# A change to a kernel

A Trainium2 kernel in Tile for eight cores. Each change is traced through the code before it is run; then its result is given, and at the end why.

## The reference

~~~python
import jax, jax.numpy as jnp
from jax import lax
import numpy as np
D_MODEL = 1024
BATCH = 1
SEQ = 256
DEPTH = 2
N_A_LAYERS = DEPTH // 2
N_B_LAYERS = DEPTH - N_A_LAYERS
D_FF = 2816
D_RNN = 1344
N_LRU_BLOCKS = 16
LRU_BLOCK = D_RNN // N_LRU_BLOCKS
CONV_WIDTH = 4
LRU_C = 8.0
N_HEADS = 16
HEAD_DIM = 64
D_ATTN = N_HEADS * HEAD_DIM
Q_BLOCK = 128
EPS = 1e-6
kernel_name = "yoco_rglru_forgetting_attention_macaron"
def rms_norm(x, g):
    xf = x.astype(jnp.float32)
    y = xf * lax.rsqrt(jnp.mean(xf * xf, axis=-1, keepdims=True) + EPS)
    return (y * g.astype(jnp.float32)).astype(x.dtype)
def swiglu(x, w_gate, w_up, w_down):
    return (jax.nn.silu(x @ w_gate) * (x @ w_up)) @ w_down
def causal_depthwise_conv(x, w, b):
    S = x.shape[1]
    xp = jnp.pad(x, ((0, 0), (CONV_WIDTH - 1, 0), (0, 0)))
    y = b
    for k in range(CONV_WIDTH):
        y = y + xp[:, k:k + S] * w[k]
    return y
def rg_lru(x, w_a, b_a, w_x, b_x, lam):
    Bn, S, _ = x.shape
    xb = x.reshape(Bn, S, N_LRU_BLOCKS, LRU_BLOCK)
    r = jax.nn.sigmoid(jnp.einsum('bsnc,ncd->bsnd', xb, w_a).reshape(Bn, S, D_RNN) + b_a)
    i = jax.nn.sigmoid(jnp.einsum('bsnc,ncd->bsnd', xb, w_x).reshape(Bn, S, D_RNN) + b_x)
    log_a = -LRU_C * r.astype(jnp.float32) * jax.nn.softplus(-lam.astype(jnp.float32))
    a = jnp.exp(log_a)
    u = jnp.sqrt(-jnp.expm1(2.0 * log_a)) * (i * x).astype(jnp.float32)
    def combine(c1, c2):
        a1, b1 = c1
        a2, b2 = c2
        return a1 * a2, a2 * b1 + b2
    _, h = lax.associative_scan(combine, (a, u), axis=1)
    return h.astype(x.dtype)
def recurrent_block(x, w_in, conv_w, conv_b, w_a, b_a, w_x, b_x, lam, w_out):
    gx = x @ w_in
    gate, rec = gx[..., :D_RNN], gx[..., D_RNN:]
    rec = causal_depthwise_conv(rec, conv_w, conv_b)
    rec = rg_lru(rec, w_a, b_a, w_x, b_x, lam)
    return (jax.nn.gelu(gate) * rec) @ w_out
def shared_kv(h, g, w_kv, w_f, b_f):
    Bn, S, _ = h.shape
    hn = rms_norm(h, g)
    kv = (hn @ w_kv).reshape(Bn, S, 2, N_HEADS, HEAD_DIM)
    k = kv[:, :, 0].transpose(0, 2, 1, 3)
    v = kv[:, :, 1].transpose(0, 2, 1, 3)
    log_f = jax.nn.log_sigmoid((hn @ w_f + b_f).astype(jnp.float32))
    c = jnp.cumsum(log_f, axis=1).transpose(0, 2, 1)
    return k, v, c
def forgetting_attention(xq, w_q, w_o, k, v, c):
    Bn, S, _ = xq.shape
    q = (xq @ w_q).reshape(Bn, S, N_HEADS, HEAD_DIM).transpose(0, 2, 1, 3) * (HEAD_DIM ** -0.5)
    outs = []
    for blk in range(S // Q_BLOCK):
        q0 = blk * Q_BLOCK
        end = q0 + Q_BLOCK
        logits = jnp.einsum('bhqd,bhkd->bhqk', q[:, :, q0:end], k[:, :, :end]).astype(jnp.float32)
        logits = logits + c[:, :, q0:end, None] - c[:, :, None, :end]
        qpos = q0 + jnp.arange(Q_BLOCK)
        kpos = jnp.arange(end)
        logits = jnp.where(kpos[None, :] <= qpos[:, None], logits, -jnp.inf)
        p = jax.nn.softmax(logits, axis=-1).astype(v.dtype)
        outs.append(jnp.einsum('bhqk,bhkd->bhqd', p, v[:, :, :end]))
    o = jnp.concatenate(outs, axis=2).transpose(0, 2, 1, 3).reshape(Bn, S, D_ATTN)
    return o @ w_o
def setup_float32(seed: int = 0) -> dict:
    key = jax.random.key(0)
    ks = iter(jax.random.split(key, 40))
    f32 = jnp.float32
    def nrm(shape, fan_in):
        return jax.random.normal(next(ks), shape, f32) * (fan_in ** -0.5)
    def gain(shape):
        return 1.0 + 0.05 * jax.random.normal(next(ks), shape, f32)
    def small(shape):
        return 0.02 * jax.random.normal(next(ks), shape, f32)
    L, NA, NB = DEPTH, N_A_LAYERS, N_B_LAYERS
    x = jax.random.normal(next(ks), (BATCH, SEQ, D_MODEL), f32)
    u = jax.random.uniform(next(ks), (NA, D_RNN), f32, minval=0.9, maxval=0.999)
    a0 = u ** (1.0 / LRU_C)
    rg_lambda = jnp.log(a0) - jnp.log1p(-a0)
    return {
        "x": x,
        "ffn1_pre_g": gain((L, D_MODEL)),
        "ffn1_w_gate": nrm((L, D_MODEL, D_FF), D_MODEL),
        "ffn1_w_up": nrm((L, D_MODEL, D_FF), D_MODEL),
        "ffn1_w_down": nrm((L, D_FF, D_MODEL), D_FF),
        "ffn1_post_g": gain((L, D_MODEL)),
        "mix_pre_g": gain((L, D_MODEL)),
        "mix_post_g": gain((L, D_MODEL)),
        "ffn2_pre_g": gain((L, D_MODEL)),
        "ffn2_w_gate": nrm((L, D_MODEL, D_FF), D_MODEL),
        "ffn2_w_up": nrm((L, D_MODEL, D_FF), D_MODEL),
        "ffn2_w_down": nrm((L, D_FF, D_MODEL), D_FF),
        "ffn2_post_g": gain((L, D_MODEL)),
        "rg_w_in": nrm((NA, D_MODEL, 2 * D_RNN), D_MODEL),
        "rg_conv_w": nrm((NA, CONV_WIDTH, D_RNN), CONV_WIDTH),
        "rg_conv_b": small((NA, D_RNN)),
        "rg_w_a": nrm((NA, N_LRU_BLOCKS, LRU_BLOCK, LRU_BLOCK), LRU_BLOCK),
        "rg_b_a": small((NA, D_RNN)),
        "rg_w_x": nrm((NA, N_LRU_BLOCKS, LRU_BLOCK, LRU_BLOCK), LRU_BLOCK),
        "rg_b_x": small((NA, D_RNN)),
        "rg_lambda": rg_lambda,
        "rg_w_out": nrm((NA, D_RNN, D_MODEL), D_RNN),
        "kv_norm_g": gain((D_MODEL,)),
        "w_kv": nrm((D_MODEL, 2 * D_ATTN), D_MODEL),
        "w_fgate": nrm((D_MODEL, N_HEADS), D_MODEL),
        "b_fgate": jax.random.uniform(next(ks), (N_HEADS,), f32, minval=1.0, maxval=4.0),
        "attn_w_q": nrm((NB, D_MODEL, D_ATTN), D_MODEL),
        "attn_w_o": nrm((NB, D_ATTN, D_MODEL), D_ATTN),
    }
def reference_float32(x, ffn1_pre_g, ffn1_w_gate, ffn1_w_up, ffn1_w_down, ffn1_post_g,
              mix_pre_g, mix_post_g,
              ffn2_pre_g, ffn2_w_gate, ffn2_w_up, ffn2_w_down, ffn2_post_g,
              rg_w_in, rg_conv_w, rg_conv_b, rg_w_a, rg_b_a, rg_w_x, rg_b_x, rg_lambda, rg_w_out,
              kv_norm_g, w_kv, w_fgate, b_fgate, attn_w_q, attn_w_o):
    h = x
    k = v = c = None
    for layer in range(DEPTH):
        if layer == N_A_LAYERS:
            k, v, c = shared_kv(h, kv_norm_g, w_kv, w_fgate, b_fgate)
        f = swiglu(rms_norm(h, ffn1_pre_g[layer]), ffn1_w_gate[layer], ffn1_w_up[layer], ffn1_w_down[layer])
        h = h + 0.5 * rms_norm(f, ffn1_post_g[layer])
        hn = rms_norm(h, mix_pre_g[layer])
        if layer < N_A_LAYERS:
            j = layer
            m = recurrent_block(hn, rg_w_in[j], rg_conv_w[j], rg_conv_b[j], rg_w_a[j], rg_b_a[j],
                                rg_w_x[j], rg_b_x[j], rg_lambda[j], rg_w_out[j])
        else:
            j = layer - N_A_LAYERS
            m = forgetting_attention(hn, attn_w_q[j], attn_w_o[j], k, v, c)
        h = h + rms_norm(m, mix_post_g[layer])
        f = swiglu(rms_norm(h, ffn2_pre_g[layer]), ffn2_w_gate[layer], ffn2_w_up[layer], ffn2_w_down[layer])
        h = h + 0.5 * rms_norm(f, ffn2_post_g[layer])
    return h
_drawn_inputs = setup_float32
def setup_float32(seed=0):
    import zlib
    import numpy as np
    out = dict(_drawn_inputs(seed))
    spreads = {}
    factors = {'rg_b_a': 8.0, 'rg_b_x': 8.0}
    for name, (base, spread) in spreads.items():
        noise = np.random.default_rng([zlib.crc32(name.encode()), seed]).standard_normal(out[name].shape)
        drawn = base * np.exp(spread * noise) if base else spread * noise
        out[name] = __import__('jax').numpy.asarray(drawn.astype(out[name].dtype))
    for name, factor in factors.items():
        out[name] = (out[name] * factor).astype(out[name].dtype)
    return out
def setup_inputs():
    return {k: jnp.asarray(v).astype(jnp.bfloat16) for k, v in setup_float32(0).items()}
def reference(**inputs):
    out = reference_float32(**{k: v.astype(jnp.float32) for k, v in inputs.items()})
    return jax.tree.map(lambda v: v.astype(jnp.bfloat16), out)
~~~

## The kernel

This version passes the check below. Parts that the changes do not touch are left out, as marked.

~~~python
import ml_dtypes
import numpy as np
from concourse import mybir
import concourse.bass as bass
from concourse.masks import make_identity
BF = mybir.dt.bfloat16
F32 = mybir.dt.float32
I32 = mybir.dt.int32
ALU = mybir.AluOpType
AF = mybir.ActivationFunctionType
AX = mybir.AxisListType
NCORE = 8
SEQ = 256
D = 1024
KD = D // 128
FF = 2816 // NCORE
FT = [0, 128, 224]
RN = 1344
RC = RN // NCORE
LB = 84
NCH = 4
T = SEQ // NCH
TO = T // NCORE
EPS = 1e-6
RM = 1597163007.0
RK = 0.41845249106775806
RS = -3.192782686806177
RC0 = 4.582501825809571
ALLG = [list(range(8))]
SYNC = mybir.DependencyInfo(mybir.DependencyClass.Sync, mybir.DependencyReason.DATA)
def input_shard_spec():
    A = ("core_a", "core_b", "hbm")
# ... lines 33 to 52 left out
def kernel(tc, ins, outs):
    nc = tc.nc
    out = outs[0]
    with (
        tc.sbuf_pool(name="w", bufs=1) as wp,
        tc.sbuf_pool(name="s", bufs=2) as sp,
        tc.sbuf_pool(name="r", bufs=1) as rp,
        tc.psum_pool(name="pm", bufs=5) as pm,
        tc.psum_pool(name="psm", bufs=3) as psm,
    ):
        K = Kernel(tc, ins, out, wp, sp, rp, pm, psm)
        K.build()
class Kernel:
    def __init__(self, tc, ins, out, wp, sp, rp, pm, psm):
        self.tc, self.nc, self.ins, self.out = tc, tc.nc, ins, out
        self.wp, self.sp, self.rp, self.pm, self.psm = wp, sp, rp, pm, psm
    def mm(self):
        return self.pm.tile([128, 512], F32, name="mm")
    def small(self, n):
        return self.psm.tile([128, 512], F32, name="sm")
    def dma(self, out, in_):
        inst = self.nc.sync.dma_start(out=out, in_=in_)
        if self.gate is not None:
            self.tc.add_manual_dep(inst.ins, self.gate.ins.name, SYNC, reason="pace the loads")
        return inst
    def ffn_tiles(self, name, l):
        wp = self.wp
        n = "f2b" if (name, l) == ("ffn2", 1) else name
        W = [wp.tile([128, KD, FF], BF, name=f"{n}g"), wp.tile([128, KD, FF], BF, name=f"{n}u"),
             wp.tile([128, 3, D], BF, name=f"{n}d")]
        self.nc.gpsimd.memset(W[2][0:32, 2], 0.0)
        return W
    def ffn_pieces(self, name, l, W, n=2):
# ... lines 86 to 90 left out
        ps = []
# ... lines 92 to 96 left out
        return ps
    def pump(self, n, gate):
        self.gate = gate
        for _ in range(n):
            if self.pieces:
                self.pieces.pop(0)()
        self.gate = None
    def build(self):
        nc, tc, ins, wp, sp = self.nc, self.tc, self.ins, self.wp, self.sp
        self.gate = None
        nc.scalar.add_instruction(mybir.InstLoadActFuncSet(act_func_set_id=6, name=nc.get_next_instruction_name()))
        self.ident = wp.tile([128, 128], BF, name="ident")
        make_identity(nc, self.ident[:])
        xs = wp.tile([128, 2, D], BF, name="xs")
        xv = ins["x"][0].rearrange("(a p) d -> p a d", p=128)
        gB = wp.tile([128, D], BF, name="gB")
# ... lines 113 to 115 left out
        crow = wp.tile([8, RC], BF, name="crow")
# ... lines 117 to 126 left out
        NG = 16
        grow = wp.tile([NG, D], BF, name="grow")
        nc.gpsimd.memset(grow[:], 0.0)
        bf2 = wp.tile([33, 1], BF, name="bf2")
        nc.gpsimd.memset(bf2[:], 0.0)
        self.onesD = wp.tile([128, 128], BF, name="onesD")
        nc.vector.memset(self.onesD[:], 1.0 / D)
        hi = float(np.float32(EPS / KD).astype(ml_dtypes.bfloat16))
        self.ones2 = wp.tile([2, 128], BF, name="ones2")
        nc.vector.memset(self.ones2[:], 1.0)
        self.epsr = wp.tile([2, 3 * KD * TO], BF, name="epsr")
# ... lines 138 to 147 left out
        xo = wp.tile([NCH * TO, D], BF, name="xo")
# ... lines 149 to 151 left out
        win = wp.tile([128, KD, 384], BF, name="win")
        nc.gpsimd.memset(win[:, :, 2 * RC:], 0.0)
        wv_ = ins["rg_w_in"][0].rearrange("(k p) (h f) -> p k h f", p=128, h=2)
        wa = wp.tile([97, 2, 128], BF, name="wa")
        wx = wp.tile([97, 2, 128], BF, name="wx")
        dg = wp.tile([97, 4, 2, 128], BF, name="dg")
# ... lines 158 to 160 left out
        wout = wp.tile([LB, 2, D], BF, name="wout")
        def rgsmall():
            for t_, nm, bn in ((wa, "rg_w_a", "rg_b_a"), (wx, "rg_w_x", "rg_b_x")):
                self.dma(t_[0:LB, :, 0:LB], ins[nm][0].rearrange("n c d -> c n d"))
                self.dma(t_[96:97, :, 0:LB], ins[bn][:, :].rearrange("o (n c) -> o n c", n=2))
            self.dma(dg[96:97, 0, :, 0:LB], ins["rg_conv_b"][:, :].rearrange("o (n c) -> o n c", n=2))
        rgp = [lambda h=h: self.dma(win[:, :, h * RC:h * RC + RC], wv_[:, :, h, bass.ds(pid * RC, RC)]) for h in (1, 0)]
        rgp += [rgsmall, lambda: self.dma(wout[:], ins["rg_w_out"][0].rearrange("(n c) d -> c n d", n=2))]
        wkv = wp.tile([128, KD, 2, 128], BF, name="wkv")
        kvv = ins["w_kv"][:, :].rearrange("(k p) (h f) -> p k h f", p=128, h=2)
        wf2 = wp.tile([128, KD, 2], BF, name="wf2")
        wf = wp.tile([128, KD, 33], BF, name="wf")
        nc.gpsimd.memset(wf[:], 0.0)
        wq = wp.tile([128, KD, 128], BF, name="wq")
        wo = wp.tile([128, D], BF, name="wo")
        def fgate():
            self.dma(wf2[:], ins["w_fgate"][:, :].rearrange("(k p) f -> p k f", p=128))
            self.dma(bf2[0:1, :], ins["b_fgate"][0:1].unsqueeze(0))
            self.dma(bf2[32:33, :], ins["b_fgate"][1:2].unsqueeze(0))
            nc.gpsimd.tensor_copy(out=wf[:, :, 0:1], in_=wf2[:, :, 0:1])
            nc.gpsimd.tensor_copy(out=wf[:, :, 32:33], in_=wf2[:, :, 1:2])
            nc.gpsimd.tensor_copy(out=self.bfc[:], in_=bf2[:])
        self.mask = wp.tile([128, 128], BF, name="mask")
# ... lines 184 to 194 left out
        NS = len(stages)
# ... lines 196 to 198 left out
        for s in range(NS):
            for c in range(NCH):
                self.rx[s, c] = wp.tile([128, NCORE, KD, TO], BF, name=f"rx{s}_{c}")
                shared.append(self.rx[s, c][:])
                if s < NS - 1:
                    self.ev[s, c] = wp.tile([128, NCORE, KD, TO], BF, name=f"ev{s}_{c}")
                    shared.append(self.ev[s, c][:])
        self.evr = {}
        for s in range(NS - 1):
            if stages[s + 1] == "ffn":
                for c in range(NCH):
                    self.evr[s, c] = wp.tile([128, NCORE, TO], F32, name=f"evr{s}_{c}")
                    shared.append(self.evr[s, c][:])
        for c in range(NCH):
            self.ev["kv", c] = wp.tile([128, NCORE, KD, TO], BF, name=f"evkv_{c}")
            shared.append(self.ev["kv", c][:])
        self.og = [wp.tile([T, D], BF, name=f"og{c}") for c in range(NCH)]
# ... lines 216 to 219 left out
        self.gpre = [("mix_pre_g", 0), ("ffn2_pre_g", 0), ("ffn1_pre_g", 1), ("mix_pre_g", 1), ("ffn2_pre_g", 1), None]
        E = mybir.EngineType
        with tc.collective(replica_groups=ALLG, shared_outs=shared, sems=len(shared)) as cc:
            self.cc = cc
            self.semi = 0
            N = NS * NCH
            def body(i):
                s, c = divmod(i, NCH)
                if s == 0:
                    rhs = lambda k: self.xnT[:, k, c * T:(c + 1) * T]
                else:
                    rhs = lambda k: self.ev[s - 1, c][:, :, k, :]
                return getattr(self, stages[s])(s, c, Ws[s] if stages[s] == "ffn" else None, rhs)
# ... lines 233 to 243 left out
    def startup(self, xs, gB, crow):
        nc, wp, sp = self.nc, self.wp, self.sp
        self.xnT = wp.tile([128, KD, SEQ], BF, name="xnT")
        ss = wp.tile([128, 2], F32, name="ss0")
        rs = wp.tile([128, 2], F32, name="rs0")
        xg = wp.tile([128, 2, D], BF, name="xg")
        for i in range(2):
            junk = self.rp.tile([128, D], BF, name="junk")
            nc.scalar.activation(junk[:], xs[:, i], AF.Square, scale=1.0 / 32.0, accum_out=ss[:, i:i + 1])
        cT = self.cT = wp.tile([LB, 2, 8], F32, name="cT")
        ps = self.psm.tile([128, 2, 8], BF, name="sm")
# ... lines 255 to 258 left out
        warm = self.warm = wp.tile([1, 2], F32, name="warm")
        nc.vector.memset(warm[:], 0.0)
        nc.scalar.activation(warm[:], warm[:], AF.Tanh)
        for i in range(2):
            nc.vector.tensor_scalar(out=ss[:, i:i + 1], in0=ss[:, i:i + 1], scalar1=EPS, scalar2=None, op0=ALU.add)
            ops = self.rsqrt_ops(rs[:, i:i + 1], ss[:, i:i + 1], [128, 1], f"x{i}")
            ops[0]()
            nc.vector.tensor_tensor(out=xg[:, i], in0=xs[:, i], in1=gB[:], op=ALU.mult)
            for op in ops[1:]:
                op()
            dgl = wp.tile([128, 128], BF, name=f"dgl{i}")
            nc.vector.tensor_scalar(out=dgl[:], in0=self.ident[:], scalar1=rs[:, i:i + 1], scalar2=RK, op0=ALU.mult, op1=ALU.mult)
            for hf in range(2):
                ps = self.pm.tile([128, 4, 128], F32, name="mm")
                for k in range(4):
                    kk = hf * 4 + k
                    nc.tensor.matmul(ps[:, k, :], lhsT=xg[:, i, kk * 128:(kk + 1) * 128], rhs=dgl[:], start=True, stop=True)
                dst = self.xnT[:, hf * 4:hf * 4 + 4, i * 128:(i + 1) * 128]
                if hf == 0:
                    nc.scalar.copy(out=dst, in_=ps[:])
                else:
                    nc.vector.tensor_copy(out=dst, in_=ps[:])
        self.rec = wp.tile([97, 2, SEQ + 3], BF, name="rec")
        self.xc = wp.tile([97, 2, SEQ], BF, name="xc")
        self.hs = wp.tile([LB, 2, SEQ], F32, name="hs")
        self.kaug = wp.tile([97, 2, SEQ], BF, name="kaug")
        self.qaug = wp.tile([97, 2, SEQ], BF, name="qaug")
        self.ones33 = wp.tile([33, SEQ], F32, name="ones33")
        self.v = wp.tile([T, NCH, 128], BF, name="v")
        self.z = wp.tile([33, SEQ], F32, name="z")
        self.bfc = wp.tile([33, 1], F32, name="bfc")
        for t_ in (self.rec, self.xc, self.kaug, self.qaug):
            nc.gpsimd.memset(t_[:], 0.0)
        for o in (self.rec[96:97], self.xc[96:97], self.qaug[64:65], self.qaug[96:97], self.ones33[:]):
            nc.gpsimd.memset(o, 1.0)
    def startup2(self, grow, xo):
        nc, wp, sp = self.nc, self.wp, self.sp
        NO = NCH * TO
        self.h = [wp.tile([128, KD, TO], F32, name=f"h{c}") for c in range(NCH)]
        ps = self.psm.tile([128, KD, NO], BF, name="sm")
        for k in range(KD):
            nc.tensor.transpose(ps[:, k, :], xo[:, k * 128:(k + 1) * 128], self.ident[:NO, :NO])
        for c in range(NCH):
            nc.vector.tensor_copy(out=self.h[c][:], in_=ps[:, :, c * TO:(c + 1) * TO])
        gT = wp.tile([128, KD, 16], F32, name="gT")
        ps = self.psm.tile([128, KD, 16], BF, name="sm")
        for k in range(KD):
            nc.tensor.transpose(ps[:, k, :], grow[:, k * 128:(k + 1) * 128], self.ident[:16, :16])
        nc.vector.tensor_scalar(out=gT[:], in0=ps[:], scalar1=RK, scalar2=None, op0=ALU.mult)
        for nm in ("ffn1_post_g", "ffn2_post_g"):
            i = self.gidx[nm]
# ... lines 310 to 315 left out
    def lam(self, crow):
# ... lines 317 to 319 left out
        sp_ = wp.tile([LB, 2], F32, name="spl")
        e_ = wp.tile([LB, 2], F32, name="spe")
# ... lines 322 to 324 left out
        nc.vector.tensor_scalar(out=sp_[:], in0=lam, scalar1=-1.0, scalar2=0.0, op0=ALU.mult, op1=ALU.max)
        nc.vector.tensor_tensor(out=sp_[:], in0=sp_[:], in1=e_[:], op=ALU.add)
        self.m4 = wp.tile([LB, 3, 2], F32, name="m4")
        for i, f in enumerate((-4.0, -8.0, 4.0)):
            nc.vector.tensor_scalar(out=self.m4[:, i], in0=sp_[:], scalar1=f, scalar2=None, op0=ALU.mult)
    def next_sem(self):
        self.semi += 1
        return self.cc.sems[self.semi - 1]
    def a2a(self, dst, src):
        sem = self.next_sem()
        inc = self.cc.remote_dma_broadcast_einops(dst[:].rearrange("p r d t -> p r (d t)"), src[:].rearrange("p s d t -> p s (d t)"),
                                                  remote_sem=sem, rearrange="R p S f -> S p R f")
        self.cc.wait_inc(sem, inc, acquire=[dst[:]])
    def gather(self, dst, src):
        sem = self.next_sem()
        inc = self.cc.remote_dma_broadcast_einops(dst[:].rearrange("p r d t -> p r (d t)"), src[:].rearrange("p d t -> p (d t)"),
                                                  remote_sem=sem, repeat="R p f -> S p R f")
        self.cc.wait_inc(sem, inc, acquire=[dst[:]])
    def step(self, new, old, first, second):
        nc, sp = self.nc, self.sp
        run = lambda g, ph: g[ph]() if g is not None and ph in g else None
        kind = self.kind(new)
        isrg = self.isrg = self.kind(old) == "rg"
        run(old, "old_pre")
        if kind == "rg":
            run(new, "A1")
            run(new, "A1b")
            run(new, "A2")
        elif kind == "ffn":
            run(new, "pre")
        if second is not None and second["gpre"] is None:
            self.finish(second["c"], second["hb"])
            second = None
        if first is not None:
            self.post_sum(first)
        if kind == "ffn":
            run(new, "A1")
        run(old, "tr")
        ops = []
        live = [p for p in (second, first) if p is not None]
        if first is not None:
            ops.append(lambda: nc.vector.tensor_tensor(out=first["fg"][:], in0=first["psf"][:], in1=self.gcol(first["gpost"]), op=ALU.mult))
        if second is not None:
            ops += self.post_gain(second)
        side = run(old, "early") or []
        if kind == "rg":
            run_ops = side
            for k, op in enumerate(run_ops):
                op()
                if k in (0, 2, 3) and len(ops) > (1 if first is not None else 0):
                    ops.pop()()
            side = []
            run(old, "mid")
            ops[:0] = run(new, "la")
        if live:
            nst = len(live)
            ps = self.psm.tile([128, nst, KD, TO], F32, name="sm")
            r = sp.tile([128, nst, TO], F32, name=f"rstd{nst}")
            ms = sp.tile([128, nst, TO], F32, name=f"ms{nst}")
            nc.tensor.matmul(ps[:], lhsT=self.ones2[:], rhs=self.epsr[:, :nst * KD * TO], start=True, stop=False, skip_group_check=True)
            for q, p in enumerate(live):
                nc.tensor.matmul(ps[:, q], lhsT=self.onesD[:], rhs=p["sq"][:], start=False, stop=True, skip_group_check=True)
                p["r1"] = r[:, q]
                p["r"] = r[:, q].unsqueeze(1).to_broadcast([128, KD, TO])
            ops.append(lambda: nc.vector.tensor_reduce(out=ms[:], in_=ps[:].rearrange("p q d t -> p q t d"), axis=AX.X, op=ALU.add))
            ops += self.rsqrt_ops(r[:], ms[:], [128, nst, TO], f"rq{nst}")
        run(old, "mid0")
        if kind == "att":
            run(new, "pre")
        if kind != "rg" and not isrg:
            run(old, "mid")
        for op in side[:2]:
            op()
        side = side[2:]
        nfill = len(ops) - 4
        more = (run(new, "chain") or []) + (run(old, "fill") or [])
        for k, op in enumerate(ops):
            op()
            if side:
                side.pop(0)()
            elif more and k >= nfill:
                more.pop(0)()
        for op in side + more:
            op()
        run(old, "filled")
        if second is not None:
            self.post_send(second)
        run(new, "sc")
        if first is not None:
            self.post_h(first)
        if kind != "rg":
            run(new, "A2")
        if kind != "rg" and isrg:
            run(old, "mid")
        if first is not None and first["gpre"] is not None:
            first["sq"] = sp.tile([128, KD, TO], BF, name="sq2")
            nc.scalar.activation(first["sq"][:], self.h[first["c"]][:], AF.Square)
        run(new, "A2d")
    def kind(self, g):
        return None if g is None else g["kind"]
    def rsqrt(self, y, x, shape, tag="rq"):
        for op in self.rsqrt_ops(y, x, shape, tag):
            op()
    def rsqrt_ops(self, y, x, shape, tag):
        nc, sp = self.nc, self.sp
        y0 = sp.tile(shape, F32, name=f"{tag}y")[:]
        e = sp.tile(shape, F32, name=f"{tag}e")[:]
        v = nc.vector
        return [
            lambda: v.tensor_scalar(out=y0.bitcast(I32), in0=x.bitcast(I32), scalar1=-0.5, scalar2=RM, op0=ALU.mult, op1=ALU.add),
            lambda: v.tensor_tensor(out=e, in0=y0, in1=y0, op=ALU.mult),
            lambda: v.tensor_tensor(out=e, in0=e, in1=x, op=ALU.mult),
            lambda: v.scalar_tensor_tensor(out=e, in0=e, scalar=RS, in1=e, op0=ALU.add, op1=ALU.mult),
            lambda: v.scalar_tensor_tensor(out=y, in0=e, scalar=RC0, in1=y0, op0=ALU.add, op1=ALU.mult),
        ]
    def gcol(self, g):
        return self.gT[:, :, self.gidx[g[0]] + g[1]].unsqueeze(2).to_broadcast([128, KD, TO])
    def new_post(self, s, c):
        return dict(s=s, c=c, gpost=self.gpost[s], gpre=self.gpre[s])
    def post_sum(self, p):
        nc, sp = self.nc, self.sp
        psf = p["psf"] = self.psm.tile([128, KD, TO], F32, name="sm")
        rx = self.rx[p["s"], p["c"]]
        for r in range(NCORE):
            nc.tensor.matmul(psf[:], lhsT=self.ident[:], rhs=rx[:, r], start=(r == 0), stop=(r == NCORE - 1))
        p["sq"] = sp.tile([128, KD, TO], BF, name="sq")
        nc.scalar.activation(p["sq"][:], psf[:], AF.Square)
        p["fg"] = sp.tile([128, KD, TO], F32, name="fg")
    def post_h(self, p):
        nc, sp = self.nc, self.sp
        h = self.h[p["c"]]
        fg = p["fg"]
        nc.vector.tensor_tensor(out=fg[:], in0=fg[:], in1=p["r"], op=ALU.mult)
        if p["gpre"] is None:
            p["hb"] = sp.tile([128, KD, TO], BF, name="hb")
            nc.vector.tensor_tensor(out=p["hb"][:], in0=h[:], in1=fg[:], op=ALU.add)
            return
        m = nc.vector.tensor_tensor(out=h[:], in0=h[:], in1=fg[:], op=ALU.add)
        if (p["s"], p["c"]) in self.evr:
            hn = sp.tile([128, KD, TO], BF, name="hn")
            m = nc.vector.tensor_tensor(out=hn[:], in0=h[:], in1=self.gcol(p["gpre"]), op=ALU.mult)
            self.gather(self.ev[p["s"], p["c"]], hn)
        if not self.isrg:
            self.pump(2, m)
    def post_gain(self, p):
        nc, sp = self.nc, self.sp
        h = self.h[p["c"]]
        ops = []
        if (p["s"], p["c"]) not in self.evr:
            p["hg"] = sp.tile([128, KD, TO], F32, name="hg")
            ops.append(lambda: nc.vector.tensor_tensor(out=p["hg"][:], in0=h[:], in1=self.gcol(p["gpre"]), op=ALU.mult))
        if p["s"] == 2:
            p["hk"] = sp.tile([128, KD, TO], F32, name="hk")
            gk = self.gT[:, :, 12].unsqueeze(2).to_broadcast([128, KD, TO])
            ops.append(lambda: nc.vector.tensor_tensor(out=p["hk"][:], in0=h[:], in1=gk, op=ALU.mult))
        return ops
    def post_send(self, p):
        nc, sp = self.nc, self.sp
        s, c = p["s"], p["c"]
        if (s, c) in self.evr:
            sem = self.next_sem()
            dst = self.evr[s, c]
            inc = self.cc.remote_dma_broadcast_einops(dst[:], p["r1"], remote_sem=sem, repeat="R p f -> S p R f")
            self.cc.wait_inc(sem, inc, acquire=[dst[:]])
        else:
            hn = sp.tile([128, KD, TO], BF, name="hn")
            nc.vector.tensor_tensor(out=hn[:], in0=p["hg"][:], in1=p["r"], op=ALU.mult)
            self.gather(self.ev[s, c], hn)
        if s == 2:
            hkn = sp.tile([128, KD, TO], BF, name="hkn")
            nc.vector.tensor_tensor(out=hkn[:], in0=p["hk"][:], in1=p["r"], op=ALU.mult)
            self.gather(self.ev["kv", c], hkn)
    def down(self, s, c, kt):
        nc, sp = self.nc, self.sp
        fs = sp.tile([128, NCORE, KD, TO], BF, name="fs")
        fv = fs[:].rearrange("p s d t -> p d s t")
        per = min(4, 512 // T)
        for b in range(KD // per):
            ps = self.pm.tile([128, per, T], F32, name="mm")
            for j in range(per):
                dt = b * per + j
                for i, (w, r) in enumerate(kt):
                    nc.tensor.matmul(ps[:, j], lhsT=w(dt), rhs=r, start=(i == 0), stop=(i == len(kt) - 1))
            m = nc.scalar.copy(out=fv[:, b * per:(b + 1) * per], in_=ps[:].rearrange("p d (s t) -> p d s t", s=NCORE))
        if s == 1:
            self.pump(2, m)
        self.a2a(self.rx[s, c], fs)
    def proj(self, tiles, rhs, halves=2):
        nc = self.nc
        n = KD // halves
        seen = set()
        for hf in range(halves):
            for bank, o, w in tiles:
                for k in range(hf * n, (hf + 1) * n):
                    st = bank not in seen
                    seen.add(bank)
                    m = nc.tensor.matmul(o, lhsT=w(k), rhs=rhs(k), start=st, stop=(k == KD - 1), skip_group_check=True)
        return m
    def ffn(self, s, c, W, rhs):
        nc, sp = self.nc, self.sp
        L = {}
        n = KD // 2
        def up(hf, which=(0, 1)):
            wg, wu, wd = W
            if "pg" not in L:
                L["pg"] = self.pm.tile([128, 3, T], F32, name="mm")
                L["pu"] = self.pm.tile([128, 3, T], F32, name="mm")
            for o, w in [((L["pg"], wg), (L["pu"], wu))[q] for q in which]:
                for j, f in enumerate(FT):
                    for k in range(hf * n, hf * n + n):
                        m = nc.tensor.matmul(o[:, j], lhsT=w[:, k, f:f + 128], rhs=rhs(k), start=(k == 0 and j == 0), stop=(k == KD - 1), skip_group_check=True)
            return m
        def a2():
            up(1)
            if s == 3:
                self.kv(c, L)
        def a2d():
            th = sp.tile([128, 3, T], BF, name="th")
            ac = L["ac"] = sp.tile([128, 3, T], BF, name="ac")
            cs = sp.tile([128, 3, T], BF, name="cs")
            if s == 0:
                nc.scalar.activation(th[:], L["pg"][:], AF.Tanh, scale=0.5)
                nc.vector.scalar_tensor_tensor(out=cs[:], in0=th[:], scalar=1.0, in1=L["pg"][:], op0=ALU.add, op1=ALU.mult)
                nc.vector.scalar_tensor_tensor(out=ac[:], in0=cs[:], scalar=0.5, in1=L["pu"][:], op0=ALU.mult, op1=ALU.mult)
            else:
                r2 = self.evr[s - 1, c][:].rearrange("p r t -> p (r t)").unsqueeze(1).to_broadcast([128, 3, T])
                gr = sp.tile([128, 3, T], F32, name="gr")
                nc.vector.tensor_tensor(out=gr[:], in0=L["pg"][:], in1=r2, op=ALU.mult)
                nc.scalar.activation(th[:], gr[:], AF.Tanh, scale=0.5)
                ur = sp.tile([128, 3, T], F32, name="ur")
                nc.vector.tensor_tensor(out=ur[:], in0=L["pu"][:], in1=r2, op=ALU.mult)
                nc.vector.scalar_tensor_tensor(out=cs[:], in0=gr[:], scalar=0.5, in1=ur[:], op0=ALU.mult, op1=ALU.mult)
                nc.vector.scalar_tensor_tensor(out=ac[:], in0=th[:], scalar=1.0, in1=cs[:], op0=ALU.add, op1=ALU.mult)
            if s == 3:
                if c == NCH - 1:
                    nc.scalar.add_instruction(mybir.InstLoadActFuncSet(act_func_set_id=6, name=nc.get_next_instruction_name()))
                    self.az = sp.tile([33, SEQ], F32, name="az")
                self.kv2(c, L)
                if c == NCH - 1:
                    self.zact(0)
        def dn():
            ac, wd = L["ac"], W[2]
            self.down(s, c, [((lambda dt, j=j: wd[:, j, dt * 128:(dt + 1) * 128]), ac[:, j]) for j in range(3)])
            if s == 3 and c < NCH - 1:
                self.kv3(c, L)
        if s == 3 and c == NCH - 1:
            return {"kind": "ffn", "pre": lambda: up(0, (0,)), "A1": lambda: up(0, (1,)), "A2": a2, "A2d": a2d, "mid0": lambda: self.zact(1),
                    "mid": dn, "fill": self.zsum, "filled": lambda: (self.zrows(), self.kv3(c, L))}
        return {"kind": "ffn", "pre": lambda: up(0, (0,)), "A1": lambda: up(0, (1,)), "A2": a2, "A2d": a2d, "mid": dn}
    def rg(self, s, c, W, rhs):
        nc, sp = self.nc, self.sp
        win = self.win
        c0 = c * T
        L = {}
        t = lambda nm, dt=F32: sp.tile([LB, 2, T], dt, name=nm)
        xc = self.xc
        def pre():
            pr = self.pm.tile([128, 2, T], F32, name="mm")
            self.proj([(0, pr[:, n], (lambda k, n=n: win[:, k, RC + n * LB:RC + n * LB + 128])) for n in range(2)], rhs, 1)
            nc.scalar.copy(out=self.rec[:LB, :, 3 + c0:3 + c0 + T], in_=pr[:LB])
        def a1b():
            pg = self.pm.tile([128, 2, T], F32, name="mm")
            self.proj([(0, pg[:, n], (lambda k, n=n: win[:, k, n * LB:n * LB + 128])) for n in range(2)], rhs, 1)
            pc = self.pm.tile([128, 2, T], F32, name="mm")
            for n in range(2):
                for k in range(4):
                    nc.tensor.matmul(pc[:, n], lhsT=self.dg[:, k, n, :], rhs=self.rec[:, n, c0 + k:c0 + k + T], start=(k == 0), stop=(k == 3))
            nc.scalar.copy(out=xc[:LB, :, c0:c0 + T], in_=pc[:LB])
            g = L["g"] = t("g", BF)
# ... lines 594 to 599 left out
        def a2():
            pz = self.pm.tile([128, 2, 2, T], F32, name="mm")
            for gi, w in enumerate((self.wa, self.wx)):
                for n in range(2):
                    nc.tensor.matmul(pz[:, gi, n], lhsT=w[:, n, :], rhs=xc[:, n, c0:c0 + T], start=True, stop=True)
            tz = L["tz"] = sp.tile([LB, 2, 2, T], F32, name="tz")
            nc.scalar.activation(tz[:], pz[:LB], AF.Tanh, scale=0.5)
        def mkla():
            la = t("la")
            spb = self.m4[:, 0].unsqueeze(2).to_broadcast([LB, 2, T])
            nc.vector.scalar_tensor_tensor(out=la[:], in0=L["tz"][:, 0], scalar=1.0, in1=spb, op0=ALU.add, op1=ALU.mult)
            tl, a2_, a = t("tl"), t("a2"), t("a")
            L.update(tl=tl, a2=a2_, a=a, la=la)
            nc.scalar.activation(tl[:], la[:], AF.Tanh, scale=-1.0)
            nc.scalar.activation(a2_[:], la[:], AF.Exp, scale=2.0)
            return []
        def chain():
            ix, w1 = L["ix"], L["w1"] = t("ix"), t("w1")
            return [lambda: nc.vector.scalar_tensor_tensor(out=ix[:], in0=L["tz"][:, 1], scalar=1.0, in1=xc[:LB, :, c0:c0 + T], op0=ALU.add, op1=ALU.mult),
                    lambda: nc.vector.scalar_tensor_tensor(out=w1[:], in0=L["a2"][:], scalar=1.0, in1=L["tl"][:], op0=ALU.add, op1=ALU.mult)]
        def a2d():
            nc.scalar.activation(L["a"][:], L["la"][:], AF.Exp)
            tg = L["tg"] = t("tg", BF)
            nc.scalar.activation(tg[:], L["g3"][:], AF.Tanh, scale=0.7978845608028654)
            nc.scalar.activation(tg[:], tg[:], AF.Identity, bias=1.0)
        def early():
            sq, u, y = t("sqw"), t("u"), t("y", BF)
            L["y"] = y
            ge, ix2 = L["ge"], L["ix2"]
            ops = self.rsqrt_ops(sq[:], L["w1"][:], [LB, 2, T], "rg")
            ops.append(lambda: nc.vector.scalar_tensor_tensor(out=u[:], in0=ix2[:], scalar=0.25 * RK, in1=sq[:], op0=ALU.mult, op1=ALU.mult))
            init = lambda n: 0.0 if c == 0 else self.hs[:, n, c0 - 1:c0]
            ops += [lambda n=n: nc.vector.tensor_tensor_scan(out=self.hs[:, n, c0:c0 + T], data0=L["a"][:, n], data1=u[:, n], initial=init(n), op0=ALU.mult, op1=ALU.add)
                    for n in range(2)]
            ops.append(lambda: nc.vector.tensor_tensor(out=y[:], in0=self.hs[:, :, c0:c0 + T], in1=ge[:], op=ALU.mult))
            return ops
        def pool():
            ge, ix2 = L["ge"], L["ix2"] = t("ge", BF), t("ix2")
            nc.gpsimd.tensor_tensor(out=ix2[:], in0=L["ix"][:], in1=L["w1"][:], op=ALU.mult)
            nc.gpsimd.tensor_tensor(out=ge[:], in0=L["tg"][:], in1=L["g"][:], op=ALU.mult)
        def dn():
            self.down(s, c, [((lambda dt, n=n: self.wout[:, n, dt * 128:(dt + 1) * 128]), L["y"][:, n]) for n in range(2)])
        return {"kind": "rg", "la": mkla, "chain": chain, "A1": pre, "A1b": a1b, "A2": a2, "A2d": a2d, "early": early, "old_pre": pool, "mid": dn}
    def kv(self, c, L):
        nc, sp = self.nc, self.sp
        c0 = c * T
        ev = self.ev["kv", c]
        pk = L["pk"] = self.pm.tile([128, 3, T], F32, name="mm")
        rhs = lambda k: ev[:, :, k, :]
        self.proj([(0, pk[:, 0], lambda k: self.wkv[:, k, 0, :]), (0, pk[:128, 2], lambda k: self.wkv[:, k, 1, :]), (0, pk[:33, 1], lambda k: self.wf[:, k, :])], rhs, halves=1)
    def kv2(self, c, L):
        nc, sp = self.nc, self.sp
        c0 = c * T
        pk = L["pk"]
        vT = L["vT"] = sp.tile([128, T], BF, name="vT")
        nc.vector.tensor_copy(out=vT[:], in_=pk[:, 2])
        for h in range(2):
            nc.scalar.copy(out=self.kaug[0:64, h, c0:c0 + T], in_=pk[64 * h:64 * h + 64, 0])
        nc.scalar.activation(self.z[:, c0:c0 + T], pk[:33, 1], AF.Identity, bias=self.bfc[:])
    def kv3(self, c, L):
        nc, sp = self.nc, self.sp
        pv = self.pm.tile([128, 128], BF, name="mm")
        nc.tensor.transpose(pv[:T], L["vT"][:], self.ident[:])
        nc.vector.tensor_copy(out=self.v[:, c], in_=pv[:T])
    def zact(self, part):
        nc, sp = self.nc, self.sp
        az = self.az
        if part == 0:
            nc.scalar.activation(az[:], self.z[:], AF.Abs)
        else:
            nc.scalar.activation(az[:], az[:], AF.Exp, scale=-1.0)
            nc.scalar.activation(az[:], az[:], AF.Ln, bias=1.0)
    def zsum(self):
        nc, sp = self.nc, self.sp
        nz = sp.tile([33, SEQ], F32, name="nz")
        cn = sp.tile([33, SEQ], F32, name="cn")
        hi = self.zhi = sp.tile([33, SEQ], BF, name="hi")
        lo = self.zlo = sp.tile([33, SEQ], BF, name="lo")
        v = nc.vector
        return [
            lambda: v.tensor_scalar(out=nz[:], in0=self.z[:], scalar1=-1.0, scalar2=0.0, op0=ALU.mult, op1=ALU.max),
            lambda: v.tensor_tensor(out=nz[:], in0=nz[:], in1=self.az[:], op=ALU.add),
            lambda: v.tensor_tensor_scan(out=cn[:], data0=self.ones33[:], data1=nz[:], initial=0.0, op0=ALU.mult, op1=ALU.add),
            lambda: v.tensor_copy(out=hi[:], in_=cn[:]),
            lambda: v.tensor_tensor(out=lo[:], in0=cn[:], in1=hi[:], op=ALU.subtract),
        ]
    def zrows(self):
        nc = self.nc
        for h in range(2):
            nc.scalar.copy(out=self.kaug[64:65, h, :], in_=self.zhi[32 * h:32 * h + 1])
            nc.vector.tensor_copy(out=self.kaug[96:97, h, :], in_=self.zlo[32 * h:32 * h + 1])
    def att(self, s, c, W, rhs):
        nc, sp = self.nc, self.sp
        c0 = c * T
        nk = c + 1
        n = nk * T
        L = {}
        def q():
            pq = self.pm.tile([128, T], F32, name="mm")
            self.proj([(0, pq[:], lambda k: self.wq[:, k, :])], rhs, halves=1)
            nc.scalar.mul(out=self.qaug[0:64, 0, c0:c0 + T], in_=pq[0:64], mul=0.125)
            nc.vector.tensor_scalar(out=self.qaug[0:64, 1, c0:c0 + T], in0=pq[64:128], scalar1=0.125, scalar2=None, op0=ALU.mult)
        def score():
            pS = L["pS"] = self.pm.tile([128, 2, n], F32, name="mm")
            for h in range(2):
                nc.tensor.matmul(pS[:T, h], lhsT=self.qaug[:, h, c0:c0 + T], rhs=self.kaug[:, h, 0:n], start=(h == 0), stop=False, skip_group_check=True)
                nc.tensor.matmul(pS[:T, h, c0:c0 + T], lhsT=self.ident[:T, :T], rhs=self.mask[:T, :T], start=False, stop=True, skip_group_check=True)
            nm = L["nm"] = sp.tile([T, 2], F32, name="nm")
            nc.vector.tensor_reduce(out=nm[:], in_=pS[:T], axis=AX.X, op=ALU.max, negate=True)
            p = L["p"] = sp.tile([T, 2, SEQ], BF, name="p")
            sm = L["sm"] = sp.tile([T, 2], F32, name="smx")
            for h in range(2):
                nc.scalar.activation(p[:, h, :n], pS[:T, h], AF.Exp, bias=nm[:, h:h + 1], accum_out=sm[:, h:h + 1])
        def norm():
            ri = sp.tile([T, 2], F32, name="ri")
            p = L["p"]
            ops = [lambda: nc.vector.reciprocal(out=ri[:], in_=L["sm"][:])]
            ops += [lambda h=h: nc.vector.tensor_scalar(out=p[:, h, :n], in0=p[:, h, :n], scalar1=ri[:, h:h + 1], scalar2=None, op0=ALU.mult) for h in range(2)]
            return ops
        def norm_now():
            for op in norm():
                op()
        def warm():
            if c == NCH - 1:
                nc.scalar.activation(self.warm[:], self.warm[:], AF.Tanh)
        def tr():
            p = L["p"]
            pt = self.pm.tile([128, 2, nk, T], BF, name="mm")
            for h in range(2):
                for kc in range(nk):
                    nc.tensor.transpose(pt[:T, h, kc, :], p[:, h, kc * T:(kc + 1) * T], self.ident[:T, :T])
            pT = L["pT"] = sp.tile([T, 2, NCH, T], BF, name="pT")
            nc.scalar.copy(out=pT[:, 0, :nk], in_=pt[:T, 0])
            nc.vector.tensor_copy(out=pT[:, 1, :nk], in_=pt[:T, 1])
        def pv():
            pT = L["pT"]
            po = self.pm.tile([128, T], F32, name="mm")
            for h in range(2):
                for kc in range(nk):
                    nc.tensor.matmul(po[64 * h:64 * h + 64, :], lhsT=self.v[:, kc, 64 * h:64 * h + 64], rhs=pT[:, h, kc, :], start=(kc == 0), stop=(kc == nk - 1))
            oT = L["oT"] = sp.tile([128, T], BF, name="oT")
            nc.scalar.copy(out=oT[:], in_=po[:])
        def dn():
            self.down(s, c, [(lambda dt: self.wo[:, dt * 128:(dt + 1) * 128], L["oT"][:])])
        return {"kind": "att", "old_pre": norm_now, "tr": tr, "pre": q, "mid0": pv, "mid": dn, "sc": score, "A2d": warm}
    def finish(self, c, hb):
        nc, sp = self.nc, self.sp
        ps = self.pm.tile([128, KD, 128], BF, name="mm")
        for k in range(KD):
            nc.tensor.transpose(ps[:TO, k, :], hb[:, k, :], self.ident[:])
        ob = self.rp.tile([TO, KD, 128], BF, name="ob")
        nc.scalar.copy(out=ob[:, 0:4], in_=ps[:TO, 0:4])
        nc.vector.tensor_copy(out=ob[:, 4:8], in_=ps[:TO, 4:8])
        sem = self.next_sem()
        o = self.og[c]
        inc = self.cc.remote_dma_broadcast_einops(o[:], ob[:].rearrange("t k f -> t (k f)"), remote_sem=sem, repeat="R t f -> S (R t) f")
        self.cc.wait_inc(sem, inc, acquire=[o[:]])
        nc.sync.dma_start(out=self.out[0, c * T:(c + 1) * T, :], in_=o[:])
~~~

## The check

Each version is built for the chip and then run in the instruction-level simulator with its race detector on. The run must end, and the outputs must be finite and agree with the reference within bounds. A version can fail by a data race, a semaphore race, a deadlock, NaN or inf, wrong values, a read of memory that it has not written, or a refusal by the build. The simulator fills memory that was never written with NaN and refuses most reads of bytes that still belong to an earlier tile. Tile gives a tile its slot at its first write; tiles of one tag take their slots in the order in which the code first writes them, while other ready work may be reordered; a deadlock over slots is found when the kernel is built.

## Change 1, to the kernel above

~~~diff
--- before.py
+++ after.py
@@ -343,83 +343,97 @@
     def step(self, new, old, first, second):
         nc, sp = self.nc, self.sp
         run = lambda g, ph: g[ph]() if g is not None and ph in g else None
-        kind = self.kind(new)
-        isrg = self.isrg = self.kind(old) == "rg"
+        kind, okind = self.kind(new), self.kind(old)
+        self.okind = okind
         run(old, "old_pre")
+        side = run(old, "early") or []
+        if second is not None and second["gpre"] is None:
+            self.finish(second["c"], second["hb"])
+            second = None
+        gain = self.post_gain(second) if second is not None else []
+        if second is not None and (second["s"], second["c"]) not in self.evr:
+            ops = self.mean_rsqrt([second])
+            ops[1:1] = gain
+            for op in ops:
+                op()
+                if side:
+                    side.pop(0)()
+            self.post_send(second)
+            second, gain = None, []
         if kind == "rg":
             run(new, "A1")
             run(new, "A1b")
             run(new, "A2")
         elif kind == "ffn":
             run(new, "pre")
-        if second is not None and second["gpre"] is None:
-            self.finish(second["c"], second["hb"])
-            second = None
+        elif kind == "att":
+            run(new, "pre")
+            for op in side:
+                op()
+            side = []
+            run(old, "tr")
         if first is not None:
             self.post_sum(first)
         if kind == "ffn":
             run(new, "A1")
-        run(old, "tr")
+        if kind != "att":
+            run(old, "tr")
+        late_sc = kind == "att" and okind != "att"
+        if not late_sc:
+            run(new, "sc")
+        for op in side:
+            op()
+            if len(gain) > 0:
+                gain.pop(0)()
+        if kind == "rg":
+            run(old, "mid")
+            run(new, "la")
         ops = []
-        live = [p for p in (second, first) if p is not None]
         if first is not None:
             ops.append(lambda: nc.vector.tensor_tensor(out=first["fg"][:], in0=first["psf"][:], in1=self.gcol(first["gpost"]), op=ALU.mult))
-        if second is not None:
-            ops += self.post_gain(second)
-        side = run(old, "early") or []
-        if kind == "rg":
-            run_ops = side
-            for k, op in enumerate(run_ops):
-                op()
-                if k in (0, 2, 3) and len(ops) > (1 if first is not None else 0):
-                    ops.pop()()
-            side = []
+        ops += gain
+        run(old, "mid0")
+        live = [p for p in (second, first) if p is not None]
+        if live:
+            ops += self.mean_rsqrt(live)
+        if kind != "rg" and okind != "rg":
             run(old, "mid")
-            ops[:0] = run(new, "la")
-        if live:
-            nst = len(live)
-            ps = self.psm.tile([128, nst, KD, TO], F32, name="sm")
-            r = sp.tile([128, nst, TO], F32, name=f"rstd{nst}")
-            ms = sp.tile([128, nst, TO], F32, name=f"ms{nst}")
-            nc.tensor.matmul(ps[:], lhsT=self.ones2[:], rhs=self.epsr[:, :nst * KD * TO], start=True, stop=False, skip_group_check=True)
-            for q, p in enumerate(live):
-                nc.tensor.matmul(ps[:, q], lhsT=self.onesD[:], rhs=p["sq"][:], start=False, stop=True, skip_group_check=True)
-                p["r1"] = r[:, q]
-                p["r"] = r[:, q].unsqueeze(1).to_broadcast([128, KD, TO])
-            ops.append(lambda: nc.vector.tensor_reduce(out=ms[:], in_=ps[:].rearrange("p q d t -> p q t d"), axis=AX.X, op=ALU.add))
-            ops += self.rsqrt_ops(r[:], ms[:], [128, nst, TO], f"rq{nst}")
-        run(old, "mid0")
-        if kind == "att":
-            run(new, "pre")
-        if kind != "rg" and not isrg:
-            run(old, "mid")
-        for op in side[:2]:
-            op()
-        side = side[2:]
         nfill = len(ops) - 4
         more = (run(new, "chain") or []) + (run(old, "fill") or [])
         for k, op in enumerate(ops):
             op()
-            if side:
-                side.pop(0)()
-            elif more and k >= nfill:
+            if more and k >= nfill:
                 more.pop(0)()
-        for op in side + more:
+        for op in more:
             op()
         run(old, "filled")
         if second is not None:
             self.post_send(second)
-        run(new, "sc")
+        if late_sc:
+            run(new, "sc")
         if first is not None:
             self.post_h(first)
         if kind != "rg":
             run(new, "A2")
-        if kind != "rg" and isrg:
-            run(old, "mid")
+            if okind == "rg":
+                run(old, "mid")
         if first is not None and first["gpre"] is not None:
             first["sq"] = sp.tile([128, KD, TO], BF, name="sq2")
             nc.scalar.activation(first["sq"][:], self.h[first["c"]][:], AF.Square)
         run(new, "A2d")
+    def mean_rsqrt(self, live):
+        nc, sp = self.nc, self.sp
+        nst = len(live)
+        ps = self.psm.tile([128, nst, KD, TO], F32, name="sm")
+        r = sp.tile([128, nst, TO], F32, name=f"rstd{nst}")
+        ms = sp.tile([128, nst, TO], F32, name=f"ms{nst}")
+        nc.tensor.matmul(ps[:], lhsT=self.ones2[:], rhs=self.epsr[:, :nst * KD * TO], start=True, stop=False, skip_group_check=True)
+        for q, p in enumerate(live):
+            nc.tensor.matmul(ps[:, q], lhsT=self.onesD[:], rhs=p["sq"][:], start=False, stop=True, skip_group_check=True)
+            p["r1"] = r[:, q]
+            p["r"] = r[:, q].unsqueeze(1).to_broadcast([128, KD, TO])
+        red = lambda: nc.vector.tensor_reduce(out=ms[:], in_=ps[:].rearrange("p q d t -> p q t d"), axis=AX.X, op=ALU.add)
+        return [red] + self.rsqrt_ops(r[:], ms[:], [128, nst, TO], f"rq{nst}")
     def kind(self, g):
         return None if g is None else g["kind"]
     def rsqrt(self, y, x, shape, tag="rq"):
@@ -464,8 +478,8 @@
             hn = sp.tile([128, KD, TO], BF, name="hn")
             m = nc.vector.tensor_tensor(out=hn[:], in0=h[:], in1=self.gcol(p["gpre"]), op=ALU.mult)
             self.gather(self.ev[p["s"], p["c"]], hn)
-        if not self.isrg:
-            self.pump(2, m)
+        if self.okind == "ffn":
+            self.pump(1 if p["s"] in (0, 3) else 2, m)
     def post_gain(self, p):
         nc, sp = self.nc, self.sp
         h = self.h[p["c"]]
@@ -488,8 +502,9 @@
             self.cc.wait_inc(sem, inc, acquire=[dst[:]])
         else:
             hn = sp.tile([128, KD, TO], BF, name="hn")
-            nc.vector.tensor_tensor(out=hn[:], in0=p["hg"][:], in1=p["r"], op=ALU.mult)
+            m = nc.vector.tensor_tensor(out=hn[:], in0=p["hg"][:], in1=p["r"], op=ALU.mult)
             self.gather(self.ev[s, c], hn)
+            self.pump(1, m)
         if s == 2:
             hkn = sp.tile([128, KD, TO], BF, name="hkn")
             nc.vector.tensor_tensor(out=hkn[:], in0=p["hk"][:], in1=p["r"], op=ALU.mult)
@@ -506,8 +521,8 @@
                 for i, (w, r) in enumerate(kt):
                     nc.tensor.matmul(ps[:, j], lhsT=w(dt), rhs=r, start=(i == 0), stop=(i == len(kt) - 1))
             m = nc.scalar.copy(out=fv[:, b * per:(b + 1) * per], in_=ps[:].rearrange("p d (s t) -> p d s t", s=NCORE))
-        if s == 1:
-            self.pump(2, m)
+        if s in (1, 4):
+            self.pump(1, m)
         self.a2a(self.rx[s, c], fs)
     def proj(self, tiles, rhs, halves=2):
         nc = self.nc
@@ -698,7 +713,7 @@
             pq = self.pm.tile([128, T], F32, name="mm")
             self.proj([(0, pq[:], lambda k: self.wq[:, k, :])], rhs, halves=1)
             nc.scalar.mul(out=self.qaug[0:64, 0, c0:c0 + T], in_=pq[0:64], mul=0.125)
-            nc.vector.tensor_scalar(out=self.qaug[0:64, 1, c0:c0 + T], in0=pq[64:128], scalar1=0.125, scalar2=None, op0=ALU.mult)
+            nc.scalar.mul(out=self.qaug[0:64, 1, c0:c0 + T], in_=pq[64:128], mul=0.125)
         def score():
             pS = L["pS"] = self.pm.tile([128, 2, n], F32, name="mm")
             for h in range(2):
@@ -716,9 +731,6 @@
             ops = [lambda: nc.vector.reciprocal(out=ri[:], in_=L["sm"][:])]
             ops += [lambda h=h: nc.vector.tensor_scalar(out=p[:, h, :n], in0=p[:, h, :n], scalar1=ri[:, h:h + 1], scalar2=None, op0=ALU.mult) for h in range(2)]
             return ops
-        def norm_now():
-            for op in norm():
-                op()
         def warm():
             if c == NCH - 1:
                 nc.scalar.activation(self.warm[:], self.warm[:], AF.Tanh)
@@ -741,7 +753,7 @@
             nc.scalar.copy(out=oT[:], in_=po[:])
         def dn():
             self.down(s, c, [(lambda dt: self.wo[:, dt * 128:(dt + 1) * 128], L["oT"][:])])
-        return {"kind": "att", "old_pre": norm_now, "tr": tr, "pre": q, "mid0": pv, "mid": dn, "sc": score, "A2d": warm}
+        return {"kind": "att", "early": norm, "tr": tr, "pre": q, "mid0": pv, "mid": dn, "sc": score, "A2d": warm}
     def finish(self, c, hb):
         nc, sp = self.nc, self.sp
         ps = self.pm.tile([128, KD, 128], BF, name="mm")
~~~

### Trace

1. The hunks in order.
 - `step`, head: `okind` replaces `isrg`. `side = run(old, "early")` is now fetched at the top. `finish` moves up.
 - `step`, new block: a `second` outside `evr` gets its own `mean_rsqrt([second])` (an "sm" PSUM tile, tags `rstd1`, `ms1`, `rq1y/e`), then `post_send`, before the new projections.
 - `step`, att: `pre`, then the `side` drain, then `tr`. For other kinds `tr` comes after `A1`, and `side` is drained later. `sc` runs early unless `late_sc`.
 - `step`, rest: `mid` and `la` move for rg; the mean/rsqrt code becomes a method.
 - `post_h`, `post_send`, `down`: the `pump` counts change.
 - `q`: the second half of `qaug` is written by `nc.scalar.mul`.
 - `norm_now` is removed. Att's dictionary has `"early": norm` instead of `"old_pre": norm_now`.

2. Indices. `body` uses `s, c = divmod(i, 4)`. `gpre` has six entries, so i runs 0 to 23 if NS is 6. `rx[i]` is filled by `down` in step i+1 (as old), and `ev` of i is read by new i+4. That fits first = i-2 and second = i-3. The driving loop is left out, as is the `stages` list. The code needs rg at s=1, kv at s=3 (ffn), att at s=4, and a last stage whose `gpre` is None. `evr` exists for s where stages[s+1] is ffn: s = 1, 2, 4. Of the stages with a `gpre`, the non-evr ones are 0 and 3.

3. Early send, first trip. At i=3, second is (0,0). Does everything it needs exist? `second["sq"]` is the `sq2` tile written at the end of the step where the item was first, and `self.h` was updated by that step's `post_h`. `ops[1:1] = gain` puts the hg multiply after the reduce and before the rsqrt. `post_send` then reads `p["hg"]` and `p["r"]`, with `r` written by the last rsqrt op. All are written before use. `second = None` keeps it out of the later `live`. The PSUM tile "sm" has nst=1, 64 fp32 columns, within a bank. The first matmul on `epsr` with start=True covers the whole tile, and the second adds on the same columns. Fine.

4. rg, middle trip i=5: old is rg, second (0,2). `side` is five rsqrt ops, u, two scans and y: nine. The early block has one reduce, one gain and five rsqrt ops, so seven side ops are popped beside them. The remaining two run in `for op in side`. `old_pre` (`pool`) has already written `L["ge"]` and `L["ix2"]`, which `early` picks up. `mid` reads `L["y"]` after that drain. At i=8 (new ffn, old rg), second is (1,1), in evr, so the early block is skipped. All nine ops run in the drain, and `mid` follows `A2`. The order holds.

5. hk for s=2, steps 11 to 14: second is in evr, `gain` holds one hk op and `side` is empty, so `ops += gain` issues it. `post_send` at the end reads `p["hk"]` after that. Closed.

6. Pump. Before step 4's `A1` the pieces issued by the printed calls are: step 2 `post_h` 1, step 3 `post_send` 1 and `post_h` 1, step 4 `post_send` 1, four in all. `rgp` has four entries. Before step 8, by the same calls: step 4 `post_h` 1, steps 5 and 6 `post_send` 2, downs in steps 5, 6 and 7 three; ten in all. The old code had twelve by then from its printed calls. The old capacity of the printed calls over the run is 40, the new one 34. The list of pieces is built in left-out lines, so whether 34 suffices cannot be settled here. Open, no fault claimed.

7. `nc.scalar.mul(out=self.qaug[0:64, 1, ...], in_=pq[64:128])`: ScalarE reads PSUM and writes SBUF, 64 partitions from start 64 to start 0. `kv2` has the same shape of move for h=1 with `nc.scalar.copy`. Legal for the engine: the Trainium skill gives ScalarE PSUM reads of any dtype.

8. `score` early. At i=16, okind is ffn, so `late_sc` is true: the score comes after `run(old, "filled")`, which holds `zrows` and `kv3`. kaug rows 64 and 96 are therefore written first. At i=17 to 19, kaug is complete, and `pre` wrote qaug for chunk c earlier in the same step. Slots: pq, pt and pS, then po and the two `down` tiles come from the five "mm" slots in that order; each is evacuated by copies that do not depend on later tiles, except pS, whose exps read only `nm`. No cycle shows.

9. Softmax normalisation. In the old code `norm_now` ran in `old_pre`, so `p` was scaled before any `tr`. Now `norm` returns a list and nothing is executed until `side` is popped. Who runs it before `tr` in each step where old is att (i = 17 to 20)?
 - i=17 and 18: second is (3,2) and (3,3), non-evr. The early block pops three side ops beside its seven. Then att's own branch drains any rest, then `run(old, "tr")`. Good.
 - i=19: second is (4,0), in evr, so nothing is popped early. The branch `elif kind == "att"` runs `pre`, `for op in side: op()`, `side = []`, then `tr`. Good.
 - i=20: new is ffn (5,0), old is att chunk 3, second is (4,1), in evr. The early block is skipped. `kind == "ffn"` runs only `pre`, then `post_sum`, `A1`, then `if kind != "att": run(old, "tr")`. The three norm ops are still in `side`. They are executed only by `for op in side` below.

10. Could dependency tracking repair step 20? `tr` issues `nc.tensor.transpose(..., p[:, h, kc*T:...], ...)` in program order before `tensor_scalar(out=p[...])`. That is a write after read: Tile makes the scaling wait for the transposes, so the transposes see the unscaled exps. pT is copied from them. `pv` in `mid0` multiplies unscaled weights by v, and nothing later multiplies by `ri`. The scaled `p` is never read.

11. Does the missing factor cancel? `dn` sends the head outputs through `wo`, and `rx` is summed over eight cores. The RMS norm after that removes only a factor common to a token, not one per head. `sm` per row and head is a sum of exp(logit - max) over up to 256 keys, different for each head as the forget biases and logits differ. So heads get mixed with weights of `sm`, finite and at least 1. Rows 192 to 255 of the attention output are wrong, and the error is added to h with a unit-RMS norm. That is well beyond rounding.

12. Ordering on the machine. Every access named is tracked by Tile; no race arises in step 20. `ri` and `smx` tiles are written once per chunk; `nm` and `p` have two slots, so step 20's late writes collide with nothing, since no further att chunk follows.

13. Weighing. The certain fault is the unnormalised softmax of the last attention chunk, because `tr` precedes the drain of `side` when the new item is ffn. It holds on every schedule, and produces finite wrong numbers. The open point is the pump count, where too few pieces would show as unwritten weights; its counts at the rg start match. The forecast is that the run ends and the last quarter of the rows disagrees with the reference.

Verdict before the run: it gives wrong values (chance of passing: 4 in 100).

### Result

The version gave wrong values.

~~~text
AssertionError: relative error 1.557842e-01 > 2e-2
assert 0.15578418041437614 < 0.02
~~~

## Trying a fix

Steps 9 to 11 of the trace found this fault at i=20: relative error 1.557842e-01 against the bound 2e-2 is the unscaled `p` of attention chunk 3 reaching `tr`. The repair must drain `side` before `run(old, "tr")` when the old item is att and the new one is not.

~~~diff
--- before.py
+++ after.py
@@ -378,4 +378,8 @@
             run(new, "A1")
         if kind != "att":
+            if okind == "att":
+                for op in side:
+                    op()
+                side = []
             run(old, "tr")
         late_sc = kind == "att" and okind != "att"
~~~

At i=20 the reciprocal and both scalings now precede the transposes, so `pT` copies normalised weights; i=17 to 19 and all rg steps keep their order. No tile is added, and the ops wait only for the exps of step 19. A second numerical fault hidden by the first is possible, but the failing run ended with an error figure rather than a race or unwritten read, which makes the pump counts a small risk. Chance of passing: 93 in 100.

The patched version passed the check.

The run confirms that draining `side` before `tr` at i=20 is enough for the check; the patched version was not run on a chip. The driving loop and the `stages` list are left out, so the step number 20 is inferred as in step 2 of the trace; the lines of the patch act only where an att item is old and the new item is of another kind or absent. The patch cures the fault. It gives up no part of the change: the three ops still follow `post_sum` and `A1`, and `gain` is empty at that step. Restoring `norm_now` under `old_pre` would mend it too, but would give up the spreading of those ops in steps 17 and 18.

## Why change 1 failed

The deciding rule comes from the code: `tr` must be issued after all three ops of `norm`, because Tile keeps the program order of conflicting accesses and cannot know that the scaled `p` was wanted. Before the change `old_pre` ran `norm_now` at the head of the step whatever the new kind was. A chip would be harmed too: the program itself computes unnormalised attention.

The trace in hindsight. Steps 9 and 10 decided it, and both hold.

Step 8 is false in a detail: "pS, whose exps read only `nm`". They take `pS[:T, h]` as input and `nm` as bias; no later tile enters, so its conclusion stands.

The counts in step 6 recompute for the printed calls: 4, 10 and 12, and totals of 40 and 34 (18 in `post_h`, 8 in `post_send`, 8 in `down`). Whether 34 suffices rested on the left-out piece list. The patched version keeps these counts and passes, which settles that doubt for the check, along with the early send and early score. Which rows were off in the failing version was not printed by the run.

To carry over. When work that ran at once becomes a list drained later, walk every pair of old and new stage kinds, the hand-over after the last chunk above all, and check that every op of the list that makes a value has been issued before the first reader that needs that value; ops that this reader does not need may stay in the list.
